# A change to a kernel

A Trainium2 kernel in raw Bass. Each change is traced through the code before it is run; then its result is given, and at the end why.

## The inputs

From the reference program:

~~~python
D_MODEL = 1024
BATCH = 1
SEQ = 256
DEPTH = 2
N_MIXERS = 2
N_SSM_LAYERS = (DEPTH + 1) // 2
N_ATTN_LAYERS = DEPTH // 2
RMS_EPS = 1e-6
SSM_GROUP = 16
SSM_GROUPS = D_MODEL // SSM_GROUP
SSM_STATE = 64
STEP_MIN = 1e-3
STEP_MAX = 1e-1
ATTN_HEAD_DIM = 64
ATTN_HEADS = D_MODEL // ATTN_HEAD_DIM
DILATED_GROUPS = ((128, 1), (512, 4), (2048, 16))
N_DIL_GROUPS = len(DILATED_GROUPS)
QKV_COLS = N_DIL_GROUPS * 3 * ATTN_HEADS * ATTN_HEAD_DIM
ATTN_BLOCK = 128
ROPE_THETA = 10000.0
PEER_HEADS = 8
PEER_N_KEYS = 128
PEER_N_EXPERTS = PEER_N_KEYS * PEER_N_KEYS
PEER_KEY_DIM = 256
PEER_HALF = PEER_KEY_DIM // 2
PEER_TOPK = 16
PEER_CHUNK = 128
kernel_name = "hybrid_s5_dilated_attn_peer"
_drawn_inputs = setup_inputs
def setup_inputs(seed: int = 0) -> dict:
    key = jax.random.key(seed)
    ks = jax.random.split(key, 20)
    f32 = jnp.float32
    nrm = jax.random.normal
    nA, nB = N_SSM_LAYERS, N_ATTN_LAYERS
    G, P, H = SSM_GROUPS, SSM_STATE, SSM_GROUP
    x = nrm(ks[0], (BATCH, SEQ, D_MODEL), f32)
    norm_mix = 1.0 + 0.02 * nrm(ks[1], (DEPTH, D_MODEL), f32)
    norm_ffn = 1.0 + 0.02 * nrm(ks[2], (DEPTH, D_MODEL), f32)
    norm_final = 1.0 + 0.02 * nrm(ks[3], (D_MODEL,), f32)
    s5_lam_re = -0.5 + 0.01 * nrm(ks[4], (nA, G, P), f32)
    s5_lam_im = jnp.pi * jnp.arange(P, dtype=f32) + 0.01 * nrm(ks[5], (nA, G, P), f32)
    s5_log_step = jax.random.uniform(ks[6], (nA, G), f32,
                                     minval=math.log(STEP_MIN), maxval=math.log(STEP_MAX))
    s5_b_re = nrm(ks[7], (nA, G, P, H), f32) * (2 * H) ** -0.5
    s5_b_im = nrm(ks[8], (nA, G, P, H), f32) * (2 * H) ** -0.5
    s5_c_re = nrm(ks[9], (nA, G, H, P), f32) * (2 * P) ** -0.5
    s5_c_im = nrm(ks[10], (nA, G, H, P), f32) * (2 * P) ** -0.5
    s5_d = nrm(ks[11], (nA, D_MODEL), f32)
    s5_w_glu = nrm(ks[12], (nA, D_MODEL, 2 * D_MODEL), f32) * D_MODEL ** -0.5
    attn_w_qkv = nrm(ks[13], (nB, D_MODEL, QKV_COLS), f32) * D_MODEL ** -0.5
    attn_w_o = nrm(ks[14], (nB, ATTN_HEADS * ATTN_HEAD_DIM, D_MODEL), f32) * (
        ATTN_HEADS * ATTN_HEAD_DIM) ** -0.5
    peer_w_q = nrm(ks[15], (DEPTH, D_MODEL, PEER_HEADS * PEER_KEY_DIM), f32) * D_MODEL ** -0.5
    peer_sub_keys = nrm(ks[16], (DEPTH, PEER_HEADS, 2, PEER_N_KEYS, PEER_HALF), f32) * PEER_HALF ** -0.5
    peer_u = nrm(ks[17], (DEPTH, PEER_N_EXPERTS, D_MODEL), f32) * D_MODEL ** -0.5
    peer_v = nrm(ks[18], (DEPTH, PEER_N_EXPERTS, D_MODEL), f32) * PEER_HEADS ** -0.5
    return {"x": x, "norm_mix": norm_mix, "norm_ffn": norm_ffn, "norm_final": norm_final,
            "s5_lam_re": s5_lam_re, "s5_lam_im": s5_lam_im, "s5_log_step": s5_log_step,
            "s5_b_re": s5_b_re, "s5_b_im": s5_b_im, "s5_c_re": s5_c_re, "s5_c_im": s5_c_im,
            "s5_d": s5_d, "s5_w_glu": s5_w_glu, "attn_w_qkv": attn_w_qkv, "attn_w_o": attn_w_o,
            "peer_w_q": peer_w_q, "peer_sub_keys": peer_sub_keys, "peer_u": peer_u,
            "peer_v": peer_v}
def setup_inputs(seed=0):
    import zlib
    import numpy as np
    out = dict(_drawn_inputs(seed))
    spreads = {}
    factors = {}
    for name, (base, spread) in spreads.items():
        noise = np.random.default_rng([zlib.crc32(name.encode()), seed]).standard_normal(out[name].shape)
        drawn = base * np.exp(spread * noise) if base else spread * noise
        out[name] = __import__('jax').numpy.asarray(drawn.astype(out[name].dtype))
    for name, factor in factors.items():
        out[name] = (out[name] * factor).astype(out[name].dtype)
    return out
~~~

## The kernel

This version passes the check below. Parts that the changes do not touch are left out, as marked.

~~~python
from collections import namedtuple
from contextlib import ExitStack
import numpy as np
import concourse.bass as bass
from concourse import mybir
F32 = mybir.dt.float32
U32 = mybir.dt.uint32
ALU = mybir.AluOpType
ACT = mybir.ActivationFunctionType
AX = mybir.AxisListType
P = 128
D = 1024
SEQ = 256
NC = SEQ // P
KT = D // P
# ... lines 16 to 22 left out
PH, NKEYS, TOPK = 8, 128, 16
QUARTERS = 4
QH, QHP = PH // QUARTERS, 2 * PH // QUARTERS
QSTEPS = QH * TOPK
HP = 2 * PH
STEPS = PH * TOPK
RING = 8
PAIRS_G = STEPS // 2
QUAD = 4
TG = P // QUAD
QUADS = STEPS // QUAD
QPQ = QUADS // QUARTERS
# ... lines 35 to 41 left out
GLU, WQ0, ITEMS0 = 0, 4, 8
WT0 = 2
QKV, WO, WQ1, ITEMS1 = 0, 18, 20, 24
# ... lines 45 to 49 left out
def item(layer, c, i):
    if layer == 0:
        return i - WQ0 if c == 0 else WT0 + i
    return WT0 + ITEMS0 + ITEMS1 * c + i
def norm_event(layer, c, ffn):
    return 4 * layer + 2 * c + ffn
def build(nc, x, gains, lam, b_in, c_out, d_skip, w_glu, w_qkv, w_o, w_q, keys, experts, consts,
          masks, out):
    ctx = ExitStack()
    with ctx:
        def sb(name, shape, dt=F32):
            return ctx.enter_context(nc.sbuf_tensor(name, shape, dt))
        def sem(name):
            return ctx.enter_context(nc.semaphore(name))
        X = sb("X", [P, NC, D])
        H = sb("H", [P, D])
        Hrep = sb("Hrep", [P, QUAD, D])
        hT = sb("hT", [P, KT, P])
# ... lines 68 to 74 left out
        lay = sb("lay", [P, NC, 2, QUAD, QUADS])
# ... lines 76 to 84 left out
        mx = sb("mx", [P, NC * HEADS])
        nmx = sb("nmx", [P, NC * HEADS])
        den = sb("den", [P, NC * HEADS])
        rden = sb("rden", [P, NC * HEADS])
        skip = sb("skip", [P, KT])
        ps = ctx.enter_context(nc.psum_tensor("ps", [P, 8, 512], F32))
# ... lines 91 to 95 left out
        def banks(a, b):
            return ps[:, a:b, :].rearrange("p b n -> p (b n)")
# ... lines 98 to 127 left out
        keysT = view(area, 12288, HP, NKEYS)
        qT = view(area, 14336, 2, QHP, P)
        qs = sb("qs", [P, 512])
        def top_k_places(small, big):
            best, pos, posi, posj = [view(small, 192 + 32 * i, QH, TOPK) for i in range(4)]
            return TopK(stop=view(small, 0, QHP, TOPK), itop=view(small, 64, QHP, TOPK).bitcast(U32),
                        itopf=view(small, 128, QHP, TOPK), best=best, pos=pos.bitcast(U32),
# ... lines 135 to 138 left out
                        gex=view(small, 384, QH, TOPK), S2=view(big, 0, QHP, NKEYS),
                        cand=view(big, 512, QH, TOPK * TOPK), eq=big)
        late = wt[:, 1].rearrange("p k n -> p (k n)")
        late_scores = [view(late, 1024 + 512 * i, QHP, NKEYS) for i in range(2)]
# ... lines 143 to 163 left out
        x_in = [sem(f"x_in{c}") for c in range(NC)]
# ... lines 165 to 182 left out
        w_used = sem("w_used")
# ... lines 184 to 217 left out
        q_copied = sem("q_copied")
        first_q = sem("first_q")
        score_done = sem("score_done")
# ... lines 221 to 226 left out
        h_spread = sem("h_spread")
# ... lines 228 to 251 left out
        out_ready = sem("out_ready")
        out_done = sem("out_done")
        block = ctx.enter_context(nc.Block())
        class Gather:
            def __init__(self, slot):
                self.slot, self.done = slot, 0
            def at(self, phase, n):
                if phase is None:
                    return
                end = STEPS * phase + 2 * min(n, PAIRS_G)
                while self.done < end:
                    self.slot(self.done)
                    self.done += 1
        def event(ph, i, heads=(0, QH)):
            if ph == 0 and i == 0:
                return heads[1]
            return QUARTERS * ph + i + 2
        FIRST = [(0, 0, (h, h + 1)) for h in range(QH)]
        BANKS0 = (5, 6, 7, 4)
        PARTS0_AT = (4, 5, 6, 7, 9, 13, 17, 21, 25, 27, 30, 34)
        S5_AT = 10, 14, 19, 23, 28, 32, 37, 41, 46
        ON_POOL = {5: 1, 6: 1}
        ACT_TURNS = 3
        SPREAD_TO = (2, 3, 2, 3, 2, 3, 4, 2)
        SPREAD_BEHIND = (None, None, 0, 1, 2, 3, None, 4)
        TOPK_PARTS = 4
        GLU_AT, NORM1_AT, WQ_AT = 46, 51, 54
        QKV_AT = 3, 27
        PARTS_AT = (1, 3, 4, 5, 7, 8, 9, 10, 11, 13, 14, 15)
# ... lines 281 to 286 stand in the diff
            sp.dma_start(con[:, 0:C_IOTA], consts[:, 0:C_IOTA]).then_inc(ramp_in, 16)
            sp.dma_start(X[:, 0, :], x[0:P, :]).then_inc(x_in[0], 16)
            sp.dma_start(gain[:, :], gains[0:1, :].to_broadcast([P, D])).then_inc(gain_in, 16)
            sp.dma_start(WB.rearrange("p a b c -> p (a b c)"), b_in).then_inc(wb_in, 16)
            sp.dma_start(craw[:, :, :, :], c_out).then_inc(craw_in, 16)
            sp.dma_start(con[:, C_IOTA:C_ALL], consts[:, C_IOTA:C_ALL]).then_inc(con_in, 16)
            sp.dma_start(skip[:, :], d_skip).then_inc(skip_in, 16)
            sp.dma_start(X[:, 1, :], x[P:2 * P, :]).then_inc(x_in[1], 16)
            def weights(layer, c, first, last):
                for i in range(first, last):
                    n = item(layer, c, i)
                    if layer == 0:
                        src = w_glu[i] if i < WQ0 else w_q[0, i - WQ0]
                    elif i < WO:
                        src = w_qkv[i]
                    elif i < WQ1:
                        src = w_o[i - WO]
                    else:
                        src = w_q[1, i - WQ1]
                    if n == 1:
                        sp.wait_ge(glu_used, 2)
                    if n >= 2:
                        sp.wait_ge(w_used, n - 1)
# ... lines 310 to 313 left out
            def load_keys(phase, ready, count):
                sp.wait_ge(ready, count)
                sp.dma_start(keysT, keys[phase // NC]).then_inc(keys_in, 16)
# ... lines 317 to 328 left out
            sp.wait_ge(idx_ready, event(0, QUARTERS - 1))
# ... lines 330 to 332 left out
            for c in range(NC):
# ... lines 334 to 337 left out
                sp.wait_ge(score_done, event(1 + c, QUARTERS - 1))
# ... lines 339 to 344 left out
            for c in range(NC):
                sp.wait_ge(out_ready, c + 1)
                sp.dma_start(out[c * P:(c + 1) * P, :], H[:, :]).then_inc(out_done, 16)
            sp.wait_ge(out_done, 16 * NC)
        @block.tensor
        def _(pe):
            def slot(s):
# ... lines 352 to 355 left out
                n, j = divmod(at, QUAD)
# ... lines 357 to 359 left out
                for half in range(2):
                    for i in range(2):
                        t = j - 1 + i
                        last = pe.matmul(ps[TG * t:TG * (t + 1), half, :], S[:, u % 2, i, :],
                                         ring[:, (2 * u + i) % RING, D + half * 512:D + (half + 1) * 512],
                                         start=(n == 0), stop=(n == QUADS - 1), skip_group_check=True)
                last.then_inc(v_pe, 1)
            g = Gather(slot)
            def spread_block(phase, u, bank, behind):
                j, half = divmod(u, 2)
                rows_j = slice(TG * j, TG * (j + 1))
                if behind is not None:
                    pe.wait_ge(hrep_ready, 2 * QUAD * phase + behind + 1)
                pe.matmul(ps[:, bank, :], rep[rows_j, :], H[rows_j, half * 512:(half + 1) * 512],
                          start=True, stop=True, skip_group_check=True).then_inc(h_spread, 1)
            def spread_first():
                pe.wait_ge(normed, norm_event(0, 0, 1) + 1)
                for u in range(2 * QUAD):
                    spread_block(0, u, u % 4, u - 4 if u >= 4 else None)
            def spread_next(phase, blocks):
                for u in blocks:
                    if SPREAD_TO[u] == 4:
                        pe.wait_ge(best_ready, event(phase, 0))
                    spread_block(phase, u, SPREAD_TO[u], SPREAD_BEHIND[u])
            def phase_end(phase):
                g.at(phase, PAIRS_G - 2)
                spread_next(phase + 1, (4, 5))
                g.at(phase, PAIRS_G - 1)
                spread_next(phase + 1, (6,))
                g.at(phase, PAIRS_G)
                spread_next(phase + 1, (7,))
            def turn(src, event):
                pe.wait_ge(normed, event + 1)
                for k in range(KT):
                    last = pe.transpose(ps[:, 2 + k // 4, (k % 4) * P:(k % 4 + 1) * P],
                                        src[:, k * P:(k + 1) * P], ident)
                last.then_inc(turned, 1)
            def turn_halves(src, event, use):
                for half in range(2):
                    if half == 0:
                        pe.wait_ge(h_half, use + 1)
                    else:
                        pe.wait_ge(normed, event + 1)
                    for k in range(4 * half, 4 * half + 4):
                        last = pe.transpose(ps[:, 2 + half, (k % 4) * P:(k % 4 + 1) * P],
                                            src[:, k * P:(k + 1) * P], ident)
                    if half == 0:
                        last.then_inc(half_turned, 1)
                last.then_inc(turned, 1)
            def project(n, bank, act):
                pe.wait_ge(w_in[n % 2], 16 * (n // 2 + 1))
                for k in range(KT):
# ... lines 412 to 418 stand in the diff
                for k in range(KT):
                    if k == KT // 2 and second_half is not None:
# ... lines 421 to 451 stand in the diff
                    pe.wait_ge(bu_used, u)
                if k == KT // 2:
                    pe.wait_ge(hT_ready, norm_event(0, c, 0) + 1)
                for r in range(2):
                    for q in range(PPT):
                        quad = slice(32 * q, 32 * (q + 1))
                        last = pe.matmul(ps[:, 4 + q, r * P:(r + 1) * P], WB[quad, k, r, :],
                                         hT[quad, k, :], start=True, stop=True, skip_group_check=True)
                last.then_inc(bu_ready, 1)
            def open_y():
                pe.transpose(ps[:, 2, 0:P], ident, ident).then_inc(y_open, 1)
            def s5_y(c, k):
                u = KT * c + k
                pe.wait_ge(prod_ready, u + 1)
                if c == 0 and k in ON_POOL:
                    pe.wait_ge(pool_prod, k - min(ON_POOL) + 1)
                if k == 0 and c == 0:
# ... lines 469 to 471 left out
                for i, (w, m) in enumerate(((0, p1), (0, p3), (1, p2), (1, p4))):
                    for q in range(PPT):
                        last = pe.matmul(ps[32 * q:32 * (q + 1), 2, 0:P],
                                         CW[:, PPT * k + q, w, :], m[:, q, :],
                                         start=False, stop=(i == 3),
                                         skip_group_check=True)
                last.then_inc(y_ready, 1)
            def glu_first(k):
                pe.wait_ge(y_gelu, k + 1)
                for i in (2, 0, 3, 1):
                    if k == 0:
                        pe.wait_ge(glu_in[i], 16)
                    if i == 1:
                        if k + 1 < KT:
                            pe.wait_ge(y_base, k + 2)
                        last = pe.matmul(ps[:, 2, P:512], gT[:, k, :], wglu[1][:, k, 0:384], start=False,
                                         stop=(k == KT - 1), skip_group_check=True)
                        if k == KT - 1:
                            last = glu_rest(k)
                    else:
                        bank = (3, None, 0, 1)[i]
                        last = pe.matmul(ps[:, bank, :], gT[:, k, :], wglu[i][:, k, :], start=(k == 0),
                                         stop=(k == KT - 1), skip_group_check=True)
                    if k == KT - 1:
                        last.then_inc(glu_used, 1)
            def glu_rest(k):
                return pe.matmul(ps[:, 4, 0:P], gT[:, k, :], wglu[1][:, k, 384:512], start=(k == 0),
                                 stop=(k == KT - 1), skip_group_check=True)
            def first_scores():
# ... lines 501 to 503 left out
                def score(count, bank, i, parts=(0, 1, 2, 3)):
                    pe.wait_ge(q_copied, count)
                    for m in parts:
                        last = pe.matmul(ps[:, bank, m * P:(m + 1) * P], qT[:, i % 2, m, :],
                                         keysT[:, QHP * i + m, :], start=True, stop=True,
                                         skip_group_check=True)
                    last.then_inc(score_done, 1)
                project_turned(item(0, 0, WQ0), 4, e, parts=(0, 1), done=first_q)
# ... lines 512 to 515 left out
                project_turned(item(0, 0, WQ0), BANKS0[0], parts=(2, 3))
                score(2, BANKS0[0], 0, (2, 3))
                pe.wait_ge(best_ready, 1)
                for i in (2, 3):
                    pe.wait_ge(wq_in[i - 2], 16)
                    project_turned(None, BANKS0[i], done=wq_used, w=wq_ring[i - 2])
# ... lines 522 to 525 left out
                project_turned(item(0, 0, WQ0 + 1), BANKS0[1])
                g.at(0, 3)
                score(5, BANKS0[1], 1)
            def layer0(gphase, c):
# ... lines 530 to 534 left out
                else:
# ... lines 536 to 538 left out
                    pe.wait_ge(best_ready, event(0, 1))
# ... lines 540 to 560 left out
                for i in range(4):
# ... lines 562 to 564 left out
                    project(item(0, c, GLU + i), 4 + i, gT)
                peer_scores(gphase, 0, c, NORM1_AT, WQ_AT)
            def attn_turn(n):
# ... lines 568 to 571 left out
                for j in range(4):
                    last = pe.transpose(ps[:, 4 + m % 2, j * P:(j + 1) * P],
                                        RR[m % 2][:, j * P:(j + 1) * P], ident)
                last.then_inc(qk_turned, 1)
            def attn_s(c, half, h):
# ... lines 577 to 580 left out
                for gr in range(NG):
                    for kb in range(c + 1):
                        at = (1 - c) * 512 * (u % 2) + (gr * (c + 1) + kb) * P
                        kt = K0[rows, gr, 4 * half + h // 2, :] if kb == 0 else K1[rows, gr, h // 2, :]
                        last = pe.matmul(ps[:, 2 + at // 512, at % 512:at % 512 + P],
                                         QT[rows, gr, h // 2, :], kt, start=True, stop=True,
                                         skip_group_check=True)
                last.then_inc(s_done, 1)
            def attn_pt(c, half, h):
# ... lines 590 to 593 left out
                for j in range(NG * (c + 1)):
                    last = pe.transpose(ps[:, 5 + j // 4, (j % 4) * P:(j % 4 + 1) * P],
                                        SS[u % 2][:, j * P:(j + 1) * P], ident)
                last.then_inc(p_turned, 1)
            def attn_pv(c, half, h):
# ... lines 599 to 603 left out
                for j in range(n):
# ... lines 605 to 607 left out
                    last = pe.matmul(ps[:, 7, h * DH:(h + 1) * DH], PT[u % 2][:, j * P:(j + 1) * P], vv,
                                     start=(j == 0), stop=(j == n - 1), skip_group_check=True)
                last.then_inc(pv_done, 1)
            def layer1(gphase, c):
                e = norm_event(1, c, 0)
                g.at(gphase, 1)
                pe.wait_ge(hrep_ready, 2 * QUAD * (gphase + 1))
                turn(H, e)
                for half in range(2):
                    base = QKV_AT[half]
                    for j in range(11):
                        g.at(gphase, base + j)
                        n = 9 * (2 * c + half) + j
                        if j < 9:
# ... lines 622 to 629 left out
                            project(item(1, c, QKV + 9 * half + j), 2 + j % 2, hT)
                        if j == 2 and half == 0:
                            pe.wait_ge(best_ready, event(c + 1, 1))
# ... lines 633 to 635 left out
                    for i in range(NH + 3):
                        g.at(gphase, base + i)
                        if i == 0:
                            pe.wait_ge(best_ready, event(c + 1, QUARTERS - 1))
# ... lines 640 to 648 left out
                g.at(gphase, WO_AT)
                pe.wait_ge(o_scaled, 2 * (c + 1))
                for k in range(KT):
                    last = pe.transpose(ps[:, 2 + k // 4, (k % 4) * P:(k % 4 + 1) * P],
                                        O[:, k * P:(k + 1) * P], ident)
                last.then_inc(o_turned, 1)
                for i in range(2):
                    g.at(gphase, WO_AT + 1 + i)
                    if i == 0:
                        pe.wait_ge(oT_ready, c + 1)
                    project(item(1, c, WO + i), 4 + i, gT)
                peer_scores(gphase, 1, c, WO_AT + 3, WO_AT + 7)
            pe.wait_ge(ramp_in, 16)
            layer0(None, 0)
            layer0(0, 1)
            phase_end(0)
            layer1(1, 0)
# ... lines 666 to 671 stand in the diff
            steps = [0]
            def link(ins):
                steps[0] += 1
                ins.then_inc(act_step, 1)
                act.wait_ge(act_step, steps[0])
            def slot(s):
                u, second = divmod(s, 2)
                if not second:
                    return
                phase, at = divmod(s, STEPS)
                n, j = divmod(at, QUAD)
                if at % QSTEPS == 1:
                    act.wait_ge(idx_ready, event(phase, at // QSTEPS, (0, 1)))
                if phase == 0 and at == QSTEPS // QH + 1:
                    act.wait_ge(idx_ready, event(0, 0))
                if u >= 2:
                    act.wait_ge(v_pe, u - 1)
                for i in range(2):
                    last = act.activation(S[:, u % 2, i, :], own, ACT.Copy,
                                          scale=lay[:, phase % NC, 1, j - 1 + i, n:n + 1])
# ... lines 692 to 702 left out
            def copy_block(phase, u, bank):
                j, half = divmod(u, 2)
                act.wait_ge(h_spread, 2 * QUAD * phase + u + 1)
                act.copy(hrep(phase, j)[:, half * 512:(half + 1) * 512], ps[:, bank, :]).then_inc(hrep_ready, 1)
            def spread_h():
                for u in range(2 * QUAD):
# ... lines 709 to 712 left out
            def phase_end(phase):
                g.at(phase, PAIRS_G)
                act.wait_ge(dots_ready, PAIRS_G * (phase + 1))
                copy_next(phase + 1, (4, 5, 6))
                g.at(phase + 1, 1)
                copy_next(phase + 1, (7,))
            def root(e):
                act.wait_ge(var_ready, e + 1)
                act.activation(stat[:, 2:3], stat[:, 1:2], ACT.Sqrt).then_inc(root_ready, 1)
            def copy_turn(dst, src_ready, count, done):
                act.wait_ge(src_ready, count)
                act.copy(dst[:, :, :].rearrange("p k t -> p (k t)"), banks(2, 4)).then_inc(done, 1)
            def copy_half(half, event, use):
                if half == 0:
                    act.wait_ge(half_turned, use + 1)
                    act.copy(hT[:, 0:4, :].rearrange("p k t -> p (k t)"), ps[:, 2, :]).then_inc(half_copied, 1)
                else:
                    act.wait_ge(turned, event + 1)
                    act.copy(hT[:, 4:8, :].rearrange("p k t -> p (k t)"), ps[:, 3, :]).then_inc(hT_ready, 1)
            def peer_scores(gphase, layer, c, at_norm, at_wq):
                e, ph = norm_event(layer, c, 1), NC * layer + c
                g.at(gphase, at_norm + 1)
# ... lines 735 to 751 stand in the diff
                act.activation(gex[:, heads[0]:heads[1]], gex[:, heads[0]:heads[1]],
                               ACT.Exp).then_inc(gate_exp, 1)
                if apart:
                    g.at(*apart)
                width = QPQ // QH * (heads[1] - heads[0])
                n, at = QPQ * i + QPQ // QH * heads[0], TOPK * heads[0]
                act.wait_ge(sel_ready, e)
                for j in range(QUAD):
                    for r in range(QUAD):
                        last = act.copy(lay[TG * r:TG * (r + 1), ph % NC, :, j, n:n + width],
                                        sel[TG * j:TG * (j + 1), :, at + width * r:at + width * (r + 1)])
                    if e == 1:
                        link(last)
                        act.copy(rows[:, 0, j, 0:width],
                                 lay[:, 0, 0, j, 0:width]).then_inc((first_rows, idx_ready)[j == QUAD - 1], 1)
                if e == 1:
                    return
# ... lines 769 to 778 stand in the diff
                    if k == 1:
                        act.wait_ge(lam_dve, 2)
                    for p in range(PPT * k, PPT * (k + 1)):
                        last = act.activation(sinT[:, p, :], ramp, ACT.Copy, scale=frac[:, p:p + 1])
                    link(last)
                else:
                    act.wait_ge(x_ready, k - ACT_TURNS)
                link(act.activation(cosT[:, q, :], sinT[:, q, :], ACT.Identity, bias=round_up[:, 0:1]))
                act.activation(cosT[:, q, :], cosT[:, q, :], ACT.Identity,
                               bias=round_off[:, 0:1]).then_inc(whole_ready, 1)
            def spread_mag(k):
                if k >= 2:
                    act.wait_ge(zi_ready, k - 1)
                act.copy(MG[k % 2][:, :, 1:P], mag[:, PPT * k:PPT * (k + 1)].unsqueeze(2).to_broadcast(
                    [P, PPT, P - 1])).then_inc(mg_ready, 1)
            def table(k):
                q = slice(PPT * k, PPT * (k + 1))
                if k == 0:
# ... lines 797 to 809 left out
            def base_y(c, k):
                act.activation(ps[:, 2, 0:P], hT[:, k, :], ACT.Copy,
                               scale=skip[:, k:k + 1]).then_inc(y_base, 1)
            def gelu_y(c, k):
                u = KT * c + k
                act.wait_ge(y_ready, u + 1)
                act.activation(gT[:, k, :], ps[:, 2, 0:P], ACT.Gelu_apprx_tanh).then_inc(y_gelu, 1)
# ... lines 817 to 819 left out
            def spread_step(k):
                if k:
                    act.wait_ge(scanned, k)
                act.copy(MS[:, :, 1:P], mag[:, PPT * k:PPT * (k + 1)].unsqueeze(2).to_broadcast(
                    [P, PPT, P - 1])).then_inc(ms_ready, 1)
            def first_layer0():
# ... lines 826 to 849 left out
                for half in range(2):
                    act.wait_ge(glu_used, 2 * half + 1)
                    act.activation(sig[:, half * BLOCK:(half + 1) * BLOCK], ps[:, half, :],
                                   ACT.Sigmoid).then_inc(sig_ready, 1)
                e = norm_event(0, 0, 1)
                root(e)
                copy_half(0, e, 1)
                copy_half(1, e, 1)
                root(norm_event(0, 1, 0))
                def copy_q(i, bank, parts=slice(0, QHP)):
                    act.copy(qT[:, i % 2, parts].rearrange("p k t -> p (k t)"),
                             ps[:, bank, P * parts.start:P * parts.stop]).then_inc(q_copied, 1)
# ... lines 862 to 865 left out
                gate_quarter(*FIRST[0])
                act.wait_ge(w_used, item(0, 0, WQ0) + 1)
                copy_q(0, BANKS0[0], slice(2, 4))
                gate_quarter(*FIRST[1])
                act.wait_ge(wq_used, 1)
                act.wait_ge(score_done, 2)
# ... lines 872 to 876 left out
                act.wait_ge(w_used, item(0, 0, WQ0 + 1) + 1)
                act.wait_ge(score_done, 4)
                copy_q(1, BANKS0[1])
                for i in range(2):
                    last = act.copy(late_scores[i].rearrange("p a n -> p (a n)"), ps[:, BANKS0[2 + i], :])
                last.then_inc(score_copied, 1)
                g.at(0, PARTS0_AT[0])
                copy_turn(hT, turned, norm_event(0, 1, 0) + 1, hT_ready)
                g.at(0, PARTS0_AT[3])
                gate_quarter(0, 1, apart=(0, PARTS0_AT[3] + 1))
            def layer0(gphase, c):
# ... lines 888 to 894 left out
                for n in range(S5_AT[0] + 1, S5_AT[KT] + 1):
                    g.at(gphase, n)
                    if n in PARTS0_AT[7::4]:
                        gate_quarter(0, PARTS0_AT.index(n) // TOPK_PARTS + 1, apart=(0, n + 1))
# ... lines 899 to 904 left out
                act.wait_ge(w_used, item(0, c, GLU + 4))
# ... lines 906 to 912 left out
            def copy_pt(c, half, h):
# ... lines 914 to 917 left out
                act.copy(PT[u % 2][:, 0:n], banks(5, 7)[:, 0:n]).then_inc(pT_copied, 1)
            def layer1(gphase, c):
                e = norm_event(1, c, 0)
                g.at(gphase, 2)
                copy_turn(hT, turned, e + 1, hT_ready)
                for half in range(2):
                    base = QKV_AT[half]
                    for j in range(9 + 3):
                        g.at(gphase, base + j)
                        if half == 0 and base + j in PARTS_AT[3::4]:
                            gate_quarter(c + 1, PARTS_AT.index(base + j) // TOPK_PARTS + 1,
                                         apart=(gphase, base + j + 1))
                        if j >= 1 and j <= 9 and (j - 1) % 3 == 2:
                            act.wait_ge(w_used, item(1, c, QKV + 9 * half + j))
                            gr = (j - 1) // 3
                            dst = V0[:, gr, half * BLOCK:(half + 1) * BLOCK] if c == 0 else V1[:, gr, :]
                            act.copy(dst, ps[:, 2 + (j - 1) % 2, :]).then_inc(acc_v, 1)
                        if j >= 3 and (j - 3) % 3 < 2:
# ... lines 936 to 940 left out
                            act.copy(dst.rearrange("p m t -> p (m t)"), ps[:, 4 + m % 2, :]).then_inc(qk_copied, 1)
                    base = HEADS_AT + HALF_AT * half
                    if half == 0:
                        g.at(gphase, PARTS_AT[-1])
                        gate_quarter(c + 1, QUARTERS - 1, apart=(gphase, PARTS_AT[-1] + 1))
# ... lines 946 to 953 left out
                peer_scores(gphase, 1, c, WO_AT + 3, WO_AT + 7)
            act.wait_ge(lam_in, 16)
            act.activation(step, small[:, 2, :], ACT.Exp).then_inc(lam_act, 1)
            act.wait_ge(lam_dve, 1)
            act.activation(mag, xr, ACT.Exp).then_inc(lam_act, 1)
            act.wait_ge(lam_dve, 2)
            act.activation(sn, frac, ACT.Sin, scale=TWO_PI).then_inc(lam_act, 1)
            act.wait_ge(zeroed, 6)
            link(act.activation(absf, frac, ACT.Abs))
            act.activation(cs, absf, ACT.Sin, bias=half_pi[:, 0:1], scale=-TWO_PI).then_inc(lam_act, 1)
            root(0)
            first_layer0()
            layer0(0, 1)
            phase_end(0)
            root(norm_event(1, 0, 0))
            layer1(1, 0)
            phase_end(1)
# ... lines 971 to 979 stand in the diff
        def _(pool):
            pool.memset(CW.rearrange("p a b c -> p (a b c)"), 0.0).then_inc(zeroed, 1)
            pool.memset(half_pi[:, :], HALF_PI).then_inc(zeroed, 1)
            pool.memset(round_up[:, :], ROUND).then_inc(zeroed, 1)
            pool.memset(round_off[:, :], -ROUND).then_inc(zeroed, 1)
            for i in range(2):
                pool.memset(MG[i][:, :, 0:1], 0.0).then_inc(zeroed, 1)
            steps = [0]
            def link(ins):
                steps[0] += 1
                ins.then_inc(pool_step, 1)
                pool.wait_ge(pool_step, steps[0])
            def turns(k):
                q, shape = slice(PPT * k, PPT * (k + 1)), [P, PPT, P]
                pool.tensor_tensor(sinT[:, q, :], spread(ramp, 1, shape), spread(frac[:, q], 2, shape),
                                   ALU.mult).then_inc(x_ready, 1)
            def part_of_turn(k):
# ... lines 997 to 1044 left out
            for s in range(2 * NC * STEPS):
                phase, at = divmod(s, STEPS)
                n, j = divmod(at, QUAD)
                if s < QUAD - 1:
                    pool.wait_ge(first_rows, s + 1)
                if at % QSTEPS == (QUAD - 1 if s < QUAD else 0):
                    pool.wait_ge(idx_ready, event(phase, at // QSTEPS, (0, 1)))
                if phase == 0 and at == QSTEPS // QH:
                    pool.wait_ge(idx_ready, event(0, 0))
# ... lines 1054 to 1057 left out
                pool.indirect_dma_start(
                    ring[:, s % RING, :], None, experts[phase // NC],
                    bass.IndirectOffsetOnAxis(ap=rows[:, phase % NC, j, n:n + 1], axis=0)
                ).then_inc(landed[s % RING], 16)
        @block.vector
        def _(v):
# ... lines 1064 to 1068 left out
            def slot(s):
                u, second = divmod(s, 2)
                phase, at = divmod(s, STEPS)
                n, j = divmod(at, QUAD)
                c, b, i = phase % NC, u % 2, s % RING
                if not second:
                    if at % QSTEPS == 0:
                        v.wait_ge(idx_ready, event(phase, at // QSTEPS, (0, 1)))
                    if u >= 2:
                        v.wait_ge(gelu_ready, u - 1)
                if n == 0:
                    v.wait_ge(hrep_ready, 2 * QUAD * phase + 2 * j + 2)
# ... lines 1081 to 1087 left out
            def peer_end(phase):
                c = phase % NC
                g.at(phase, PAIRS_G)
                if phase + 1 < 2 * NC:
                    g.at(phase + 1, 1)
                v.wait_ge(v_pe, PAIRS_G * (phase + 1))
# ... lines 1094 to 1099 left out
            def norm_scale(c, e, done, h_free, count):
# ... lines 1101 to 1105 left out
                v.scalar_tensor_tensor(out=H[:, :], in0=X[:, c, :], scalar=stat[:, 3:4],
                                       in1=gain[:, :], op0=ALU.mult, op1=ALU.mult).then_inc(done, 1)
            def norm(gphase, start, c, e, done, h_free, count):
                norm_sum(c)
                g.at(gphase, start + 1)
                norm_scale(c, e, done, h_free, count)
# ... lines 1112 to 1162 left out
            def s5_rotate(c, k):
# ... lines 1164 to 1169 left out
                bre, bim = ps[:, 4:8, 0:P], ps[:, 4:8, P:2 * P]
# ... lines 1171 to 1195 left out
            def first_rotate(k):
# ... lines 1197 to 1201 left out
                bre, bim = ps[:, 4:8, 0:P], ps[:, 4:8, P:2 * P]
# ... lines 1203 to 1234 left out
            def first_layer0():
# ... lines 1236 to 1241 left out
                for half in range(2):
# ... lines 1243 to 1245 left out
                    if half == 0:
                        link(v.tensor_tensor(sig[:, cols], sig[:, cols], ps[:, 3, :], ALU.mult))
                    else:
                        v.tensor_tensor(sig[:, BLOCK:896], sig[:, BLOCK:896], ps[:, 2, P:512], ALU.mult)
                        link(v.tensor_tensor(sig[:, 896:D], sig[:, 896:D], ps[:, 4, 0:P], ALU.mult))
# ... lines 1251 to 1257 left out
            def layer0(gphase, c):
                for n in range(PARTS0_AT[0], S5_AT[KT] + 1):
                    g.at(gphase, n)
                    if n in PARTS0_AT:
                        i, part = divmod(PARTS0_AT.index(n), TOPK_PARTS)
                        top_k_part(0, i + 1, part)
# ... lines 1264 to 1280 left out
                norm(gphase, NORM1_AT, c, norm_event(0, c, 1), normed, None, 0)
                top_k(gphase, WQ_AT + 2, c, 0)
            def top_k(gphase, start, ph, i, heads=(0, QH)):
                for part in range(TOPK_PARTS):
                    g.at(gphase, start + part)
                    top_k_part(ph, i, part, heads)
            def top_k_part(ph, i, part, heads=(0, QH)):
                (best_of_halves, sum_pairs, best_of_sums, find_experts)[part](ph, i, heads)
            def best_of_halves(ph, i, heads):
# ... lines 1290 to 1293 left out
                else:
                    bank = 4 + i if ph else 4 if heads == (0, 1) else BANKS0[i]
                    sc = ps[:, bank, :].rearrange("p (a n) -> p a n", a=QHP)
                if ph == 0 and i == 0:
                    v.wait_ge(con_in, 16)
                v.wait_ge(score_done, event(ph, i, heads) if ph or i == 0 else event(0, QUARTERS - 1))
# ... lines 1300 to 1344 left out
            def find_experts(ph, i, heads):
                w = top_k_at(ph, i)
                e, nh = event(ph, i, heads), heads[1] - heads[0]
# ... lines 1348 to 1352 left out
                link(v.tensor_copy(posf2, w.posij[:, :, steps]))
                n = TOPK * nh
                eq = view(w.eq, 0, 2 * n, TOPK).rearrange("p (two s) k -> p two s k", two=2)
                shape = [P, 2, n, TOPK]
                link(v.tensor_tensor(eq, spread(posf2, 3, shape),
                                     iota.unsqueeze(1).unsqueeze(1).to_broadcast(shape), ALU.is_equal))
                for half in range(2):
                    eq4 = eq[:, half].rearrange("p (h k) i -> p h k i", h=nh)
                    last = v.tensor_tensor(eq4, eq4, spread(ihalves[:, hs, half, :], 2,
                                                            [P, nh, TOPK, TOPK]), ALU.mult)
                link(last)
                link(v.tensor_reduce(w.found[:, :, steps], eq, AX.X, ALU.add))
                if e > 1:
                    v.wait_ge(idx_ready, e - 1)
                v.scalar_tensor_tensor(out=sel[:, 0, steps], in0=w.found[:, 0, steps], scalar=float(NKEYS),
                                       in1=w.found[:, 1, steps], op0=ALU.mult, op1=ALU.add)
                v.wait_ge(gate_exp, e)
                link(v.tensor_reduce(w.gsum[:, hs], w.gex[:, hs], AX.X, ALU.add))
# ... lines 1371 to 1380 stand in the diff
                m = 2 * (n // 3) + n % 3
                v.wait_ge(w_used, item(1, c, QKV + 9 * half + j) + 1)
                shape = [P, NH, DH]
                acc, ra, rb, rr = [t.rearrange("p (h e) -> p h e", h=NH)
                                   for t in (ps[:, 2 + j % 2, :], RA, RB, RR[m % 2])]
                cos = con[:, C_COS + DH * c:C_COS + DH * (c + 1)]
                sin = con[:, C_SIN + DH * c:C_SIN + DH * (c + 1)]
                if m:
                    v.wait_ge(roped, m)
                v.tensor_tensor(ra, acc, spread(cos, 1, shape), ALU.mult)
                v.tensor_tensor(rb, acc, spread(sin, 1, shape), ALU.mult).then_inc(acc_roped, 1)
                v.wait_ge(acc_roped, m + 1)
                if m >= 2:
                    v.wait_ge(qk_turned, m - 1)
                lo, hi = slice(0, DH // 2), slice(DH // 2, DH)
                v.tensor_tensor(rr[:, :, lo], ra[:, :, lo], rb[:, :, hi], ALU.subtract)
                v.tensor_tensor(rr[:, :, hi], ra[:, :, hi], rb[:, :, lo], ALU.add).then_inc(roped, 1)
# ... lines 1398 to 1408 left out
            def attn_scale(c, half):
# ... lines 1410 to 1413 left out
                v.tensor_tensor(O[:, half * BLOCK:(half + 1) * BLOCK].rearrange("p (h e) -> p h e", h=NH),
                                ps[:, 7, :].rearrange("p (h e) -> p h e", h=NH),
                                spread(rden[:, u:u + NH], 2, [P, NH, DH]), ALU.mult).then_inc(o_scaled, 1)
            def layer1(gphase, c):
                norm(gphase, 0, c, norm_event(1, c, 0), normed, h_spread, 2 * QUAD * (2 + c))
                for half in range(2):
                    base = QKV_AT[half]
                    for n in range(1 if half == 0 else base + 1, (PARTS_AT[-1] + 1, base + 11)[half]):
                        g.at(gphase, n)
                        if half == 0 and n in PARTS_AT:
                            i, part = divmod(PARTS_AT.index(n), TOPK_PARTS)
                            top_k_part(gphase, i + 1, part)
# ... lines 1426 to 1437 left out
                v.wait_ge(w_used, item(1, c, WO + 2))
                v.tensor_tensor(X[:, c, :], X[:, c, :], banks(4, 6), ALU.add).then_inc(wo_done, 1)
                v.wait_ge(wo_done, c + 1)
                norm(gphase, WO_AT + 3, c, norm_event(1, c, 1), normed, None, 0)
                top_k(gphase, WO_AT + 9, 2 + c, 0)
            s5_lambda()
            s5_tables()
            v.wait_ge(x_in[0], 16)
            norm_halves(0, 0)
            first_layer0()
            norm_scale(1, norm_event(0, 1, 0), normed, h_spread, 2 * QUAD)
            top_k(None, 0, *FIRST[1])
            layer0(0, 1)
            peer_end(0)
            v.wait_ge(peer_done, 1)
            layer1(1, 0)
            peer_end(1)
            v.wait_ge(peer_done, 2)
# ... lines 1456 to 1463 stand in the diff
def _constants():
    con = np.zeros((P, C_ALL), np.float32)
    con[:, C_ID:C_ID + P] = np.eye(P)
    con[:, C_RAMP:C_RAMP + P] = np.arange(1, P + 1)
    con[:, C_IOTA:C_IOTA + TOPK] = np.arange(TOPK)
    con[:, C_REP:C_REP + P] = np.tile(np.eye(TG), (QUAD, QUAD))
    inv = np.float32(10000.0) ** (-np.arange(DH // 2, dtype=np.float32) / np.float32(DH // 2))
    ang = np.arange(SEQ, dtype=np.float32)[:, None] * inv.astype(np.float32)[None, :]
    for c in range(NC):
        a = np.tile(ang[c * P:(c + 1) * P], (1, 2))
        con[:, C_COS + DH * c:C_COS + DH * (c + 1)] = np.cos(a)
        con[:, C_SIN + DH * c:C_SIN + DH * (c + 1)] = np.sin(a)
    masks = np.zeros((P, M_ALL), np.float32)
    for c in range(NC):
        n = P * (c + 1)
        for g, (window, dilation) in enumerate(DILATED):
            dist = (c * P + np.arange(P))[:, None] - np.arange(n)[None, :]
# ... lines 1481 to 1528 left out
~~~

## The check

Each version is built for the chip and then run in the instruction-level simulator with its race detector on. The run must end, and the outputs must be finite and agree with the reference within bounds. A version can fail by a data race, a semaphore race, a deadlock, NaN or inf, wrong values, a read of memory that it has not written, or a refusal by the build. The simulator fills memory that was never written with NaN and refuses most reads of bytes that still belong to an earlier tile. The race detector takes semaphore waits and drains, with what follows from them, as order. Queue order serves between TensorE's matmuls and transposes, except in the row-tile case below; on another engine it does not order a compute instruction's write after an earlier compute instruction's read, whatever the distance. It also counts as data races, when nothing orders them, two engines on one PSUM bank and 32-partition quadrant, reads included; two matmuls from different row tiles of one tiling mode into one bank and quadrant; and two Pool instructions in which different Q7 cores both read or both write the same 16 partitions, the cores being counted from each operand's start partition. A wait on an engine's compute instruction covers its earlier compute instructions. Most reads of SBUF or PSUM bytes last written under another tensor's name are refused, padding included.

## Change 1, to the kernel above

~~~diff
--- before.py
+++ after.py
@@ -281,6 +281,10 @@
         HEADS_AT = 17
         HALF_AT = 21
         WO_AT = 49
+        EARLY = 1
+        LATE_AT = None, (1, 2, 4), (6, 8, 10), (14, 16, 18)
+        LAST_PARTS = (None, None, None, None, 5, 7, 9, 11, 14, 17, 20, 23, 25, 28, 31, 34)
+        LAST_NORM = 40
         @block.sync
         def _(sp):
             sp.dma_start(small[:, 0:3, :], lam).then_inc(lam_in, 16)
@@ -412,7 +416,8 @@
                     last = pe.matmul(ps[:, bank, :], act[:, k, :], wt[:, n % 2, k, :], start=(k == 0),
                                      stop=(k == KT - 1))
                 last.then_inc(w_used, 1)
-            def project_turned(n, bank, second_half=None, parts=(0, 1, 2, 3), done=None, w=None):
+            def project_turned(n, bank, second_half=None, parts=(0, 1, 2, 3), done=None, w=None,
+                               opens=True, ends=True):
                 if w is None:
                     pe.wait_ge(w_in[n % 2], 16 * (n // 2 + 1))
                     w = wt[:, n % 2]
@@ -421,31 +426,43 @@
                         pe.wait_ge(hT_ready, second_half + 1)
                     for m in parts:
                         last = pe.matmul(ps[:, bank, m * P:(m + 1) * P], w[:, k, m * P:(m + 1) * P],
-                                         hT[:, k, :], start=(k == 0 and m == parts[0]), stop=(k == KT - 1),
-                                         skip_group_check=True)
-                last.then_inc(done or w_used, 1)
+                                         hT[:, k, :], start=(opens and k == 0 and m == parts[0]),
+                                         stop=(k == KT - 1), skip_group_check=True)
+                if ends:
+                    last.then_inc(done or w_used, 1)
             def peer_scores(gphase, layer, c, at_norm, at_wq):
                 e, ph = norm_event(layer, c, 1), NC * layer + c
                 g.at(gphase, at_norm + 2)
                 turn(H, e)
-                for i in range(QUARTERS + 1):
+                quarters = EARLY if ph == 2 * NC - 1 else QUARTERS
+                for i in range(max(quarters + 1, 2)):
                     g.at(gphase, at_wq + i)
                     if i == 0:
                         pe.wait_ge(hT_ready, e + 1)
                     if i < 2:
                         spread_next(ph, (2 * i, 2 * i + 1))
-                    if i < QUARTERS:
+                    if i < quarters:
                         project_turned(item(layer, c, (WQ0, WQ1)[layer] + i), 4 + i)
                     if i == 1:
                         pe.wait_ge(keys_in, 16 * (ph + 1))
                     if i >= 1:
-                        pe.wait_ge(q_copied, event(ph, i - 1))
-                        for m in range(QHP):
-                            hp = QHP * (i - 1) + m
-                            last = pe.matmul(ps[:, 3 + i, m * P:(m + 1) * P], qT[:, (i - 1) % 2, m, :],
-                                             keysT[:, hp, :], start=True, stop=True,
-                                             skip_group_check=True)
-                        last.then_inc(score_done, 1)
+                        score_quarter(ph, i - 1)
+            def score_quarter(ph, i):
+                pe.wait_ge(q_copied, event(ph, i))
+                for m in range(QHP):
+                    last = pe.matmul(ps[:, 4 + i, m * P:(m + 1) * P], qT[:, i % 2, m, :],
+                                     keysT[:, QHP * i + m, :], start=True, stop=True,
+                                     skip_group_check=True)
+                last.then_inc(score_done, 1)
+            def last_scores():
+                for i in range(EARLY, QUARTERS):
+                    n = item(1, NC - 1, WQ1 + i)
+                    for half in range(2):
+                        g.at(2 * NC - 1, LATE_AT[i][half])
+                        project_turned(n, 4 + i, parts=(2 * half, 2 * half + 1), opens=(half == 0),
+                                       ends=(half == 1))
+                    g.at(2 * NC - 1, LATE_AT[i][2])
+                    score_quarter(2 * NC - 1, i)
             def s5_bu(c, k):
                 u = KT * c + k
                 if k >= 1:
@@ -666,6 +683,7 @@
             phase_end(1)
             layer1(2, 1)
             phase_end(2)
+            last_scores()
             g.at(3, PAIRS_G)
         @block.scalar
         def _(act):
@@ -735,17 +753,21 @@
                 root(e)
                 g.at(gphase, at_norm + 3)
                 copy_turn(hT, turned, e + 1, hT_ready)
-                for i in range(QUARTERS):
+                quarters = EARLY if ph == 2 * NC - 1 else QUARTERS
+                for i in range(max(quarters, 2)):
                     g.at(gphase, at_wq + 1 + i)
                     if i < 2:
                         copy_next(ph, (2 * i, 2 * i + 1))
-                    act.wait_ge(w_used, item(layer, c, (WQ0, WQ1)[layer] + i) + 1)
-                    if i >= 2:
-                        act.wait_ge(score_done, event(ph, i - 2))
-                    act.copy(qT[:, i % 2].rearrange("p k t -> p (k t)"),
-                             ps[:, 4 + i, :]).then_inc(q_copied, 1)
+                    if i < quarters:
+                        copy_query(ph, i, item(layer, c, (WQ0, WQ1)[layer] + i))
                 g.at(gphase, at_wq + 1 + TOPK_PARTS)
                 gate_quarter(ph, 0)
+            def copy_query(ph, i, n):
+                act.wait_ge(w_used, n + 1)
+                if i >= 2:
+                    act.wait_ge(score_done, event(ph, i - 2))
+                act.copy(qT[:, i % 2].rearrange("p k t -> p (k t)"),
+                         ps[:, 4 + i, :]).then_inc(q_copied, 1)
             def gate_quarter(ph, i, heads=(0, QH), apart=None):
                 e, gex = event(ph, i, heads), top_k_at(ph, i).gex
                 act.wait_ge(best_ready, e)
@@ -769,10 +791,17 @@
                 link(last)
                 act.copy(rows[:, ph % NC, :, n:n + width],
                          lay[:, ph % NC, 0, :, n:n + width]).then_inc(idx_ready, 1)
-            def other_gates(ph, apart):
-                for i in range(1, QUARTERS):
-                    g.at(ph, apart * (TOPK_PARTS * i - 1) + 1)
-                    gate_quarter(ph, i)
+            def last_gates():
+                ph = 2 * NC - 1
+                for n in range(PAIRS_G):
+                    g.at(ph, n)
+                    for i in range(1, QUARTERS):
+                        if i >= EARLY and n == LATE_AT[i][1] + 1:
+                            copy_query(ph, i, item(1, NC - 1, WQ1 + i))
+                        if n == LAST_PARTS[TOPK_PARTS * i + TOPK_PARTS - 1]:
+                            gate_quarter(ph, i)
+                    if n == LAST_NORM:
+                        root(8)
             def whole_turns(k):
                 q = slice(PPT * k, PPT * (k + 1))
                 if k <= ACT_TURNS:
@@ -971,9 +1000,7 @@
             root(norm_event(1, 1, 0))
             layer1(2, 1)
             phase_end(2)
-            other_gates(3, 3)
-            g.at(3, 3 * 3 * TOPK_PARTS + 4)
-            root(8)
+            last_gates()
             g.at(3, PAIRS_G)
             root(9)
         @block.gpsimd
@@ -1371,10 +1398,10 @@
                 link(v.reciprocal(w.grec[:, hs], w.gsum[:, hs]))
                 v.tensor_tensor(sel[:, 1, steps].rearrange("p (h k) -> p h k", h=nh), w.gex[:, hs],
                                 spread(w.grec[:, hs], 2, [P, nh, TOPK]), ALU.mult).then_inc(sel_ready, 1)
-            def other_quarters(ph, apart):
+            def other_quarters(ph):
                 for i in range(1, QUARTERS):
                     for part in range(TOPK_PARTS):
-                        g.at(ph, apart * (TOPK_PARTS * (i - 1) + part) + 1)
+                        g.at(ph, LAST_PARTS[TOPK_PARTS * i + part])
                         top_k_part(ph, i, part)
             def rope(c, half, j):
                 n = 9 * (2 * c + half) + j
@@ -1456,8 +1483,8 @@
             layer1(2, 1)
             peer_end(2)
             v.wait_ge(peer_done, 3)
-            other_quarters(3, 3)
-            norm(3, 3 * 3 * TOPK_PARTS + 4, 0, 8, out_ready, h_spread, 2 * QUAD * 4)
+            other_quarters(3)
+            norm(3, LAST_NORM, 0, 8, out_ready, h_spread, 2 * QUAD * 4)
             peer_end(3)
             v.wait_ge(peer_done, 4)
             norm(None, 0, 1, 9, out_ready, out_done, 16)
~~~

### Trace

1. The hunks, in order.
 - Constants `EARLY`, `LATE_AT`, `LAST_PARTS`, `LAST_NORM`: pair numbers only.
 - `project_turned`: `opens` and `ends` control the start flag and the `w_used` increment.
 - PE `peer_scores`: phase 3 now projects and scores only quarter 0. `score_quarter` (banks 4+i, `qT`, `keysT`, `q_copied`, `score_done`) and `last_scores` (items 55 to 57, banks 5 to 7, `hT`, `wt`) are new.
 - PE main: `last_scores()` follows `phase_end(2)`.
 - ACT `peer_scores`: fewer query copies in phase 3; `copy_query` is split out.
 - ACT `last_gates` replaces `other_gates` and the fixed `root(8)`.
 - DVE `other_quarters` takes its pair numbers from `LAST_PARTS`; the norm starts at `LAST_NORM`.

2. Constants. `PAIRS_G` is 64, `QSTEPS` is 32, and `event(3, i)` is 14, 15, 16, 17. `LAST_PARTS[4*i+part]` gives 5,7,9,11 / 14,17,20,23 / 25,28,31,34. Quarter i is first consumed at pair 16, 32, 48, so find_experts (11, 23, 34) precedes each consumer. `LAST_NORM` 40 equals the old `3*3*4+4`, so the norm and `root(8)` keep their places.

3. The split projection. `start=(opens and k == 0 and m == parts[0])`: the first half starts at m=0, the second has no start. Do columns 256..511 add onto stale data? The Trainium skill's PSUM page says a first_mm matmul clears bits over the whole 2 KiB bank on the quadrants it writes, and that a later matmul overwrites where the bit is clear. Here M=128, so all four quadrants of bank 5 are cleared at m=0, k=0. Column 128 (m=1) and then 256 and 384 find clear bits at k=0 and accumulate after. Between the halves PE runs only `slot`, which writes `ps[..., half, :]`, banks 0 and 1. Nothing sets or clears bank 5. The four start=True score matmuls are single-matmul groups on disjoint columns, so clearing bits costs no data.

4. Counting. `ends=(half == 1)` gives one `w_used` per item. `item(1,1,WQ1+i)` = 2+8+24+20+i = 54..57. Item 56 loads into slot 0 after `w_used` 55 (item 54 used); 57 into slot 1 after 56 (item 55's second half). No load overwrites weights between halves. `w_in` is waited on twice for the same value, and the next DMA on that semaphore cannot be issued before the second half's matmuls finish. PE order keeps `score_done` at 14, 15, 16, 17, and ACT keeps `q_copied` likewise.

5. PE and ACT in `peer_scores`, phase 3. `range(max(quarters + 1, 2))` has two trips: spread (0,1) and project item 54 to bank 4; spread (2,3), the keys wait, score 0. ACT's `range(max(quarters, 2))` also has two, copying blocks (0,1), the query, then (2,3). Spread counts stay paired. ACT then reaches `g.at(2, 61)` for `gate_quarter(3, 0)`, as DVE's fourth part at 58+3 needs.

6. First trip of `last_scores`, i=1: project at pairs 1 and 2, score at 4. ACT's `copy_query` stands at n=3, after pairs 0..2. ACT's pair 2 needs only PE's pair 0 through `v_pe`; PE has run pairs 0 and 1 before the second half. Then PE's `g.at(3, 4)` needs ACT pairs 2 and 3; pair 3 follows the copy, which waits only on the projection already issued. DVE's part at 5 waits `score_done` 15, issued after PE pair 3. No cycle. At n=1 ACT also copies block 7, which PE spread before `last_scores`; DVE's pair 1 needs it and gets it.

7. Middle, i=2: projection at 6 and 8, ACT copy at 9, score at 10. PE's `g.at(3, 8)` needs ACT pair 7, ahead of the copy; pair 9 comes after it. DVE's part at 14 waits 16: satisfied. Gate 1 at ACT n=11 needs DVE's quarter 1 parts at 5..11, whose pairs need ACT only through pair 10. That closes.

8. Last, i=3: 14 and 16, copy at 17, score at 18. ACT pair 16 and DVE pair 16 wait `idx_ready` 15, set by the gate at 11. PE needs ACT pair 15 before its second half, and pair 17 before the score. DVE's part at 25 waits 17. Gates at 23 and 34 precede pairs 32 and 48. Pool's waits use the same events, and its ring continues.

9. `qT`. i=2 overwrites slot 0 after `score_done` 14, i=3 slot 1 after 15. For i=1, slot 1 last fed phase 2's quarter 3; ACT waits `w_used` 56, an increment by a later PE matmul, and the Trainium skill's TensorE page has MATMULs complete in program order. Ordered.

10. Banks 5 to 7. Old readers: DVE's `banks(4, 6)` add precedes norm 7's `normed`, which PE awaited in `turn`; bank 6 is copied by ACT before the PV matmuls and bank 7 is read before `o_scaled`, which PE awaited. Projection → ACT by `w_used`; ACT → score by `q_copied`; score → DVE by `score_done`. Spread block 6 uses bank 4 after `best_ready` 14. Row-tiled spreads and projections never share an unordered bank.

11. `hT` is now read until pair 16 of phase 3. Its printed writers are `copy_turn`, `copy_half` and the early layers; after norm 7 none runs, because norms 8 and 9 are not turned. The final H write waits `h_spread` 32, met by block 7.

12. Scratch. Could top-k scratch overlay `wt`, `hT`, `qT` or `keysT`, now read while quarters 1 and 2 are sorted? The body of `top_k_at` is left out. In phases 1 and 2 the passing version sorts later quarters beside QKV projections reading `wt` and `hT`, and sorts quarter 0 while later scores may still read `qT` and `keysT`. A placement depending on i or phase cannot be excluded.

13. The sync queue. Formerly PE projected item 55 before waiting for keys; now it waits for `keys_in` 64 and scores quarter 0 before item 55. If sp put item 57 (wait `w_used` 56) ahead of phase 3's keys, each side would wait on the other. Those calls are among left-out lines 339 to 344. The printed lines show no such order. Item 56 ahead of the keys would be harmless.

14. Names. `score_quarter`, `copy_query`, `last_gates` and `last_scores` are defined in the engine closures that call them. `LATE_AT[0]` is None but both users start at i=1. `ACT.copy` and PE operands have unchanged shapes.

15. Weighing: no fault is found in printed lines. The riskiest new accesses are the second-half matmuls with no start, closed by the bank-wide clear of `opens and k == 0 and m == parts[0]`, and the moved keys wait, which rests on an unseen queue order. The forecast is a pass, with a deadlock in the sync queue as the leading alternative.

Verdict before the run: it passes the check (chance of passing: 80 in 100).

### Result

The version passed the check. It also gave the right result on a Trainium2 chip.

## Why change 1 passed

A near version deadlocked:

~~~text
DeadlockException: Deadlock detected!
simulate(): machine quiescent with 55 timeline(s) still parked — deadlock:
  core 0 I-12173: parked on SemWait { wait: SyncWait { sync_type: semaphore, id: 165, ant_name: Some("gate_exp"), wait_mode: sem_ge_imm, wait_value: Some(15), wait_reg: None }, receive_overhead_ns: 7 }
  core 0 I-213: parked on SemWait { wait: SyncWait { sync_type: semaphore, id: 201, ant_name: Some("out_ready"), wait_mode: sem_ge_imm, wait_value: Some(1), wait_reg: None }, receive_overhead_ns: 0 }
[cut]
~~~

From that version to this one:

~~~diff
--- before.py
+++ after.py
@@ -799,5 +799,5 @@
                         if i >= EARLY and n == LATE_AT[i][1] + 1:
                             copy_query(ph, i, item(1, NC - 1, WQ1 + i))
-                        if n == LAST_PARTS[TOPK_PARTS * i - 1]:
+                        if n == LAST_PARTS[TOPK_PARTS * i + TOPK_PARTS - 1]:
                             gate_quarter(ph, i)
                     if n == LAST_NORM:
~~~

The easiest place to break is the moment when ACT runs each late gate, because ACT and DVE wait on each other inside it. The rule comes from the code: `gate_quarter` waits for `best_ready` and then increments `gate_exp`, while DVE's `find_experts` runs `v.wait_ge(gate_exp, e)` before it goes on to the next quarter. So gate i must be issued before ACT blocks on anything that DVE does only after quarter i's own fourth part, and this version puts it at that part's pair. `if n == LAST_PARTS[TOPK_PARTS * i + TOPK_PARTS - 1]:` gives 11, 23 and 34 for i = 1, 2, 3, the pairs of DVE's `find_experts`.

The near version used `TOPK_PARTS * i - 1`. For i = 1 that is index 3, which holds None, so gate 1 never runs. For i = 2 it is index 7, pair 11, so ACT would run gate 2 there and wait for `best_ready` 16. DVE, also at pair 11, is in quarter 1 and waits for `gate_exp` at `event(3, 1)` = 15, which only the missing gate would supply in time. The message prints exactly this wait, `gate_exp` value 15. The `out_ready` wait for 1 is likely the sync queue waiting behind it for the final output. The ACT side of the cycle is read from the code; the cut message does not show it.

The trace in hindsight. The forecast was right. Steps 2, 7 and 8 decided it: gates at 11, 23 and 34, at DVE's own fourth parts, with gate 1 supplying `idx_ready` 15 before pair 16. Gate placement was checked there, though step 15 named other accesses as riskiest.

Step 1 is false in "pair numbers only": `EARLY` = 1 is a count of quarters, used in `range(EARLY, QUARTERS)`. Step 11 is false in "the final H write": the write that waits for `h_spread` 32 is norm 8's, while norm 9 writes `H` last and waits for `out_done` 16.

Steps 12 and 13 rested on left-out lines. The pass settles both doubts for the simulator: no scratch overlay was reported as a race, and the sync queue's keys and item 57 did not deadlock. The chip run also gave the right result.

To carry over. When a fixed schedule of parts is replaced by an index table shared by two engines, evaluate the index for every quarter on both sides, and check that the gate one engine waits for is really issued, before the other engine blocks on a later quarter.
